# A change to a kernel

A Trainium2 kernel in raw Bass. Each change is traced through the code before it is run; then its result is given, and at the end why.

## The inputs

From the reference program:

~~~python
D_MODEL = 1024
BATCH = 1
SEQ = 256
DEPTH = 2
GRID_W = 64
CTX_LEN = 256
N_MIXERS = 4
HEAD_DIM = 64
ROPE_BASE = 10000.0
RMS_EPS = 1e-6
D_FF = ((8 * D_MODEL // 3 + 255) // 256) * 256
N_MOD = 6
DA_HEADS = D_MODEL // (2 * HEAD_DIM)
DA_VDIM = 2 * HEAD_DIM
Q_BLOCK = 128
SC_WIDTH = 3
WA_HEADS = D_MODEL // HEAD_DIM
WA_KV_HEADS = 4
WINDOW = 128
W_BLOCK = WINDOW
HG_EXPAND = 128
HG_HEADS = D_MODEL // HG_EXPAND
HG_DK = HG_EXPAND
HG_DV = D_MODEL // HG_HEADS
HG_FDIM = HG_HEADS * HG_DK
CHUNK = 64
DEPTH_2 = 1
SSD_EXPAND = 2
D_SSD = SSD_EXPAND * D_MODEL
SSD_HEADDIM = 64
SSD_HEADS = D_SSD // SSD_HEADDIM
SSD_GROUPS = 8
SSD_STATE = 128
SSD_CONV = 4
SSD_CHUNK = 128
D_XBC = D_SSD + 2 * SSD_GROUPS * SSD_STATE
POOL_WINDOWS = (2, 4, 8, 16)
POOL_GROUPS = len(POOL_WINDOWS)
D_POOL = D_MODEL
POOL_GDIM = D_POOL // POOL_GROUPS
N_BRANCHES = 2
SPLIT_OFFSETS = (D_SSD, D_SSD + D_XBC, D_SSD + D_XBC + SSD_HEADS, D_SSD + D_XBC + SSD_HEADS + D_POOL)
N_EXPERTS = 64
def setup_inputs(seed=0):
    out = dict(first_inputs(seed))
    for name, value in second_inputs(seed + 1).items():
        if name != "x":
            out[name + "_2"] = value
    return out
def setup_inputs(seed=0):
    import zlib
    import numpy as np
    out = dict(_drawn_inputs(seed))
    spreads = {}
    factors = {'norm2_g': 2.961,
     'da_subln_g': 3.337,
     'norm_mix_g_2': 4.364,
     'conv_b_2': 27.408,
     'D_skip_2': 48.008,
     'ssd_norm_g_2': 39.874,
     'pool_scale_2': 12.378,
     'final_norm_g_2': 7.665,
     'norm_ffn_g_2': 5.221,
     'router_bias_2': 3.98}
    for name, (base, spread) in spreads.items():
        noise = np.random.default_rng([zlib.crc32(name.encode()), seed]).standard_normal(out[name].shape)
        drawn = base * np.exp(spread * noise) if base else spread * noise
        out[name] = jnp.asarray(drawn.astype(out[name].dtype))
    for name, factor in factors.items():
        out[name] = (out[name] * factor).astype(out[name].dtype)
    return out
~~~

## The kernel

This version passes the check below. Parts that the changes do not touch are left out, as marked.

~~~python
import math
from contextlib import ExitStack
import numpy as np
import concourse.bass as bass
import concourse.mybir as mybir
F32 = mybir.dt.float32
F32R = mybir.dt.float32r
ALU = mybir.AluOpType
ACT = mybir.ActivationFunctionType
AX = mybir.AxisListType.X
P = 128
T = 256
D = 1024
KD = D // P
TILE = 1024
FF = 2816
KF = FF // P
NE = 64
EPS = 1e-6
BIG = 1e30
SMALLS = {}
CONSTS = {}
def _layout(table, parts):
    at = 0
    for name, n in parts:
        table[name] = (at, n)
        at += n
    return at
N_SMALL = _layout(SMALLS, [
    ("c", 8), ("c_ctx", 8), ("c_2", 8), ("ada_b0", 48), ("ada_b1", 48), ("b_ada_2", 48),
    ("norm1_g0", 8), ("norm1_g1", 8), ("norm2_g0", 8), ("norm2_g1", 8), ("final_g", 8),
    ("subln", 1), ("sc_conv", 24), ("norm_mix", 8), ("conv_w", 128), ("conv_b", 32),
    ("dskip", 16), ("ssd_g", 16), ("pool_scale", 8), ("norm_ffn", 8), ("final_g2", 8),
    ("dt_bias", 32), ("a_log", 32), ("router_bias", 64), ("lam", 256),
])
N_CONST = _layout(CONSTS, [("ident", P), ("triu", P), ("cos", T), ("sin", T), ("invw", 64)])
class Engine:
    def __init__(self, sem):
        self.sem = sem
        self.count = 0
        self.todo = []
        self.seen = {}
    def wait(self, *tokens):
        for tok in tokens:
            if tok is None:
                continue
            sem, value = tok
            if self.seen.get(sem.name, 0) < value:
                self.seen[sem.name] = value
                self.todo.append(lambda e, s=sem, v=value: e.wait_ge(s, v))
    def op(self, fn, *waits):
        self.wait(*waits)
        self.count += 1
        self.todo.append(lambda e: fn(e).then_inc(self.sem, 1))
        return (self.sem, self.count)
    def quiet(self, fn, *waits):
        self.wait(*waits)
        self.todo.append(fn)
    def run(self, e):
        for fn in self.todo:
            fn(e)
def program(nc, I, out, plan):
    ctx = ExitStack()
    with ctx:
        def sb(name, shape, dt=F32):
            return ctx.enter_context(nc.sbuf_tensor(name, shape, dt))
        def sem(name):
            return ctx.enter_context(nc.semaphore(name))
        banks = [ctx.enter_context(nc.psum_tensor(f"bank{i}", [P, 512], F32)) for i in range(8)]
        pe, act, dve, pool, sp = (Engine(sem(f"s_{n}")) for n in ("pe", "act", "dve", "pool", "sp"))
        NRAW = 4
        NASIS = 2
        NSPLIT = 4
        AHEAD = 2
        raw = [sb(f"raw{i}", [P, TILE]) for i in range(NRAW + NASIS)]
        whi = [sb(f"whi{i}", [P, TILE], F32R) for i in range(NSPLIT)]
        wlo = [sb(f"wlo{i}", [P, TILE], F32R) for i in range(NSPLIT)]
        RR = sb("RR", [P, 15360], F32R)
        small = sb("small", [P, N_SMALL])
        const = sb("const", [P, N_CONST])
        ones_d = sb("ones_d", [P, P])
        ones_h = sb("ones_h", [P, P])
        ones_1 = sb("ones_1", [P, 1])
        ones_g = sb("ones_g", [P, P])
        xT = sb("xT", [P, KD, T])
        nsq = sb("nsq", [P, KD, T])
        nr = sb("nr", [P, T])
        vecs = sb("vecs", [P, 392])
        arena = sb("arena", [P, 12480])
        work = sb("work", [P, 4096])
        def sm(name, a=0, b=None):
            o, n = SMALLS[name]
            return small[:, o + a:o + (n if b is None else b)]
        def cn(name, a=0, b=None):
            o, n = CONSTS[name]
            return const[:, o + a:o + (n if b is None else b)]
        ident, triu = cn("ident"), cn("triu")
        def ar(at, *shape):
            n = int(np.prod(shape))
            v = arena[:, at:at + n]
            if len(shape) == 2:
                v = v.rearrange("p (a b) -> p a b", a=shape[0])
            elif len(shape) == 3:
                v = v.rearrange("p (a b c) -> p a b c", a=shape[0], b=shape[1])
            return v
        class Pair:
            def __init__(self, at, nk, w):
                n = nk * w
                self.hi = RR[:, at:at + n].rearrange("p (k w) -> p k w", k=nk)
                self.lo = RR[:, at + n:at + 2 * n].rearrange("p (k w) -> p k w", k=nk)
            def part(self, a, b):
                q = Pair.__new__(Pair)
                q.hi, q.lo = self.hi[:, :, a:b], self.lo[:, :, a:b]
                return q
            def at(self, k):
                return self.hi[:, k, :], self.lo[:, k, :]
        free = [None] * 8
        turn = [0]
        active = [list(range(8))]
        held = set()
        def bank():
            while active[0][turn[0] % len(active[0])] in held:
                turn[0] += 1
            b = active[0][turn[0] % len(active[0])]
            turn[0] += 1
            pe.wait(free[b])
            free[b] = None
            return b
        raw_sem = [sem(f"s_raw{i}") for i in range(NRAW + NASIS)]
        raw_count = [0] * (NRAW + NASIS)
        raw_free = [()] * (NRAW + NASIS)
        n_raw = [0, 0]
        split_free = [None] * NSPLIT
        fetched = {}
        n_split = [0]
        n_taken = [0]
        order = []
        ready = {}
        def source(spec):
            name, lead, k0, k1, c0, c1 = spec[:6]
            w = I[name] if lead is None else I[name][lead]
            if name == "pool_w_2":
                return w.rearrange("g (k p) n -> p (g k) n", p=P)[:, k0:k1, c0:c1]
            return w[k0 * P:k1 * P, c0:c1].rearrange("(k p) n -> p k n", p=P)
        def fetch(n):
            k0, k1, c0, c1 = plan[n][2:6]
            kind = plan[n][6]
            ring = kind == "raw"
            i = NRAW + n_raw[ring] % NASIS if ring else n_raw[ring] % NRAW
            if raw_free[i] is None:
                return False
            n_raw[ring] += 1
            v = raw[i][:, 0:(k1 - k0) * (c1 - c0)].rearrange("p (k n) -> p k n", k=k1 - k0)
            src = source(plan[n])
            sp.wait(*raw_free[i])
# ... lines 156 to 160 left out
        def prepare(n):
            i, v, tok = fetched[n]
            k, w = v.shape[1], v.shape[2]
            q = n_split[0] % NSPLIT
            n_split[0] += 1
            hi = whi[q][:, 0:k * w].rearrange("p (k n) -> p k n", k=k)
            lo = wlo[q][:, 0:k * w].rearrange("p (k n) -> p k n", k=k)
            t = act.op(lambda e: e.activation(hi, v, ACT.Copy), tok, split_free[q])
            t2 = dve.op(lambda e: e.tensor_tensor(lo, v, hi.bitcast(F32), ALU.subtract), t, tok, split_free[q])
            raw_free[i] = (t, t2)
            ready[n] = (q, hi, lo, t2)
        pend = []
        def run_pend():
            todo = pend[:]
            pend.clear()
            for f in todo:
                f()
        def tile(name, lead, k0, k1, c0, c1, kind="split"):
# ... lines 179 to 182 left out
            if plan is None:
                run_pend()
                v = raw[0][:, 0:(k1 - k0) * (c1 - c0)].rearrange("p (k n) -> p k n", k=k1 - k0)
                return (0, v, v, None) if kind == "split" else (0, v, None)
            assert plan[n] == spec
            for ring in (0, 1):
                seen = 0
                for m in range(n, min(n + (3 if ring else 12), len(plan))):
                    if ring != (plan[m][6] == "raw"):
                        continue
                    seen += 1
                    if m not in fetched and (seen > AHEAD + 3 or not fetch(m)):
                        assert m > n
                        break
                    if plan[m][6] == "split" and seen <= AHEAD + 1 and m not in ready:
                        prepare(m)
            run_pend()
            return ready[n] if kind == "split" else fetched[n]
        def mm(o, lhsT, rhs, start, stop, **kw):
            pe.quiet(lambda e: e.matmul(o, lhsT, rhs, start=start, stop=stop, **kw))
        def mm_end(o, lhsT, rhs, start, stop, **kw):
            return pe.op(lambda e: e.matmul(o, lhsT, rhs, start=start, stop=stop, **kw))
        def chain(o, pairs, first=True, last=True):
            tok = None
            for i, (l, r, *w) in enumerate(pairs):
                pe.wait(*w)
                tok = (mm_end if i == len(pairs) - 1 else mm)(
                    o, l, r, first and i == 0, last and i == len(pairs) - 1)
            return tok
        def products(w, x, *tok):
            (wh, wl), (xh, xl) = w, x
            return [(wh, xh, *tok), (wh, xl), (wl, xh)]
        def split_into(pair, src, *waits):
            toks = []
            nk = src.shape[1]
            step = max(1, 512 // src.shape[2])
            for k in range(0, nk, step):
                e_ = min(k + step, nk)
                t = act.op(lambda e, k=k, e_=e_: e.activation(pair.hi[:, k:e_, :], src[:, k:e_, :], ACT.Copy), *waits)
                t = dve.op(lambda e, k=k, e_=e_: e.tensor_tensor(pair.lo[:, k:e_, :], src[:, k:e_, :],
                                                                 pair.hi[:, k:e_, :].bitcast(F32), ALU.subtract), t, *waits)
                toks += [t] * (e_ - k)
            return toks
        s_in = sem("s_in")
        s_small = sem("s_small")
# ... lines 228 to 235 left out
        t_ones = [pool.op(lambda e, m=m, v=v: e.memset(m[:, :], v))
                  for m, v in ((ones_1, 1.0), (ones_d, 1.0 / D), (ones_g, 1.0 / 256), (ones_h, 1.0 / P))]
        vec_at = [0]
        def vec(n):
            v = vecs[:, vec_at[0]:vec_at[0] + n]
            vec_at[0] += n
            assert vec_at[0] <= 392
            return v
        def silu_into(dst, src, *waits):
            return act.op(lambda e: e.activation(dst, src, ACT.Silu), *waits)
        cs3 = vec(24)
        t_c = silu_into(cs3, small[:, 0:24], t_in)
# ... lines 248 to 251 left out
        def ada(name, lead, c0, c1, conds, dst, bias, pe_steps, kind="raw"):
            nc_ = conds.shape[1]
            def half(i, k0, toks):
                r, v, tok = tile(name, lead, k0, k0 + 4, c0 + i * P, c0 + (i + 2) * P, kind)
                if k0 == 0:
# ... lines 257 to 259 left out
                if i // 2 in pe_steps:
# ... lines 261 to 266 left out
                    if k0 == 4:
                        rows = ada_acc[q][0:nc_, :]
                        t = act.op(lambda e: e.activation(rows, o, ACT.Copy), t, ada_used[q])
                        free[state["b"]] = t
                        late.append(lambda: last(i, q, t, rows, ident[0:nc_, 0:nc_], toks))
                else:
                    t = None
                    acc = ada_acc[q]
                    for k in range(4):
                        c = conds[:, 0, k0 + k:k0 + k + 1]
                        if k0 + k == 0:
                            t = dve.op(lambda e, c=c: e.tensor_scalar(acc[:, :], v[:, 0, :], c, None, ALU.mult),
                                       tok, t_c, ada_used[q])
                        else:
                            t = dve.op(lambda e, k=k, c=c: e.scalar_tensor_tensor(
                                out=acc[:, :], in0=v[:, k, :], scalar=c, in1=acc[:, :], op0=ALU.mult, op1=ALU.add),
# ... lines 283 to 287 left out
            state = {}
            def last(i, q, t, left, right, toks):
                pe.wait(t, t_ones[3], t_cn)
                b = bank()
                for j in range(2):
                    t = mm_end(banks[b][:, j * nc_:(j + 1) * nc_], left[:, j * P:(j + 1) * P], right, True, True)
                ada_used[q] = t
                src = banks[b][:, 0:2 * nc_].rearrange("p (j n) -> p j n", n=nc_)
                bb = bias[:, i:i + 2].rearrange("p (j o) -> p j o", o=1).to_broadcast([P, 2, nc_])
                free[b] = dve.op(lambda e: e.tensor_tensor(dst[:, i:i + 2, :], src, bb, ALU.add), t, t_in)
                toks.append(free[b])
# ... lines 299 to 302 left out
        def late_parts():
            todo = late[:]
            late.clear()
            for f in todo:
                f()
        def one_behind():
            late_parts()
            if behind:
                behind.pop(0)()
        def all_behind(n=0):
            while len(behind) > n:
                one_behind()
            late_parts()
        def scale_vec(dst, g, sc, *waits):
            return dve.op(lambda e: e.scalar_tensor_tensor(out=dst, in0=sc, scalar=1.0, in1=g,
                                                           op0=ALU.add, op1=ALU.mult), *waits)
        def rsqrt(v, y, u, *waits):
            t = act.op(lambda e: e.activation(y, v, ACT.Ln), *waits)
            t = act.op(lambda e: e.activation(y, y, ACT.Exp, scale=-0.5), t)
            t = dve.op(lambda e: e.scalar_tensor_tensor(out=u, in0=v, scalar=-0.5, in1=y, op0=ALU.mult, op1=ALU.mult), t)
            t = dve.op(lambda e: e.tensor_tensor(u, u, y, ALU.mult), t)
            return dve.op(lambda e: e.scalar_tensor_tensor(out=y, in0=u, scalar=1.5, in1=y, op0=ALU.add, op1=ALU.mult), t)
        def mean_sq(o, ones, nk, sq, *waits):
            pe.wait(t_ones[3], *waits)
            b = bank()
            t = chain(banks[b][:, 0:T], [(ones[:, :], sq[:, k, :]) for k in range(nk)])
            free[b] = dve.op(lambda e: e.tensor_scalar(o, banks[b][:, 0:T], EPS, None, ALU.add), t)
            return free[b]
        def norm_mod(src, a, sh, dst, *waits):
            return norm_apply(src, a, sh, dst, nr[:, :], norm_stats(src, nr[:, :], *waits))
        def norm_stats(src, nr, *waits):
            t = act.op(lambda e: e.activation(nsq[:, :, :], src, ACT.Square), *waits)
            t = mean_sq(nsq[:, 0, :], ones_d, KD, nsq, t)
            return rsqrt(nsq[:, 0, :], nr, nsq[:, 1, :], t)
        class MeanSq:
            def __init__(self):
                self.bank = None
                self.todo = []
            def add(self, k, src, *waits):
                if self.bank is None:
                    pe.wait(t_ones[3])
                    self.bank = bank()
                    held.add(self.bank)
                t = act.op(lambda e: e.activation(nsq[:, k, :], src, ACT.Square), *waits)
                self.todo.append((k, t))
                self.some(2)
            def some(self, keep):
                while len(self.todo) > keep:
                    k, t = self.todo.pop(0)
                    pe.wait(t)
                    self.tok = mm_end(banks[self.bank][:, 0:T], ones_d[:, :], nsq[:, k, :], k == 0, k == KD - 1)
            def rsqrt(self, nr):
                self.some(0)
                held.discard(self.bank)
                o = nsq[:, 0, :]
                b = self.bank
                t = free[b] = dve.op(lambda e: e.tensor_scalar(o, banks[b][:, 0:T], EPS, None, ALU.add), self.tok)
                return rsqrt(o, nr, nsq[:, 1, :], t)
        def norm_apply(src, a, sh, dst, nr, t, *waits):
# ... lines 362 to 380 left out
            return toks
        def project(name, lead, x, nk, consume, waits, c0=0, n=D, with_behind=True, flush=True):
            for cc in range(0, n, 256):
                bs = [bank(), bank()]
                for k0 in range(0, nk, 4):
                    k1 = min(k0 + 4, nk)
                    q, hi, lo, tw = tile(name, lead, k0, k1, c0 + cc, c0 + cc + 256)
                    for j in range(2):
                        pairs = []
                        for k in range(k0, k1):
                            cs = slice(j * P, (j + 1) * P)
                            pairs += products((hi[:, k - k0, cs], lo[:, k - k0, cs]), x.at(k), tw, waits[k])
                        t = chain(banks[bs[j]][:, 0:T], pairs, first=k0 == 0, last=k1 == nk)
                        if j == 1:
                            split_free[q] = t
                        if k1 == nk:
                            pend.append(lambda n=cc // P + j, b=bs[j], t=t: consume(n, b, t))
                    if k0 % 8 == 4 and with_behind:
                        one_behind()
            if flush:
                run_pend()
        def add_gated(g):
            ms = MeanSq()
            def consume(n, b, t):
                t = dve.op(lambda e: e.scalar_tensor_tensor(out=xT[:, n, :], in0=banks[b][:, 0:T],
                                                            scalar=g[:, n:n + 1], in1=xT[:, n, :],
                                                            op0=ALU.mult, op1=ALU.add), t)
                free[b] = t
                ms.add(n, xT[:, n, :], t)
            return consume, ms
# ... lines 411 to 413 left out
        def gated(pair, k, a, b, t_a, t_b, extra=None):
# ... lines 415 to 419 left out
            def finish(b, t_b):
                tb = dve.op(lambda e: e.tensor_tensor(tmp, b, tmp, ALU.mult), ta, t_b)
                t = tb
                if extra is not None:
                    t = dve.op(lambda e: e.tensor_tensor(tmp, tmp, extra[0], ALU.mult), tb, extra[1])
                q = Pair.__new__(Pair)
                q.hi, q.lo = pair.hi[:, k:k + n, :], pair.lo[:, k:k + n, :]
                toks = split_into(q, tmp, t)
                gate_used[i] = toks[-1]
                return tb, toks
            return ta, finish
        def ffn(layer, h, t_h, consume):
            hid = Pair(4096, KF, T)
            toks = []
# ... lines 434 to 436 left out
                    def take(n, b, t, half=half, c=c, fin=fin):
                        ps = banks[b][:, 0:T].rearrange("p (o t) -> p o t", o=1)
                        if half == 0:
                            free[b], f = gated(hid, 2 * c + n, ps, None, t, None)
                            fin.append(f)
                        else:
                            free[b], tk = fin[n](ps, t)
                            toks.extend(tk)
# ... lines 445 to 447 left out
        steps, toks = ada("ada_w", 0, 0, 2048, cs3[:, 0:16].rearrange("p (n k) -> p n k", n=2), mod0,
                          sm("ada_b0", 0, 16), range(8), "early")
# ... lines 450 to 471 left out
        t2 = dve.op(lambda e: e.tensor_copy(sh_c, mod0[:, 0:8, 1]), t_mod)
# ... lines 473 to 485 left out
        SWAP = [i ^ 16 for i in range(32)]
# ... lines 487 to 490 left out
        def rope(dst, src, t):
            i = n_rope[0] % 4
            n_rope[0] += 1
            a, b = rt[i], ru[i]
            t0 = act.op(lambda e: e.activation(a, src, ACT.Copy), t, rt_used[i])
            t1 = dve.op(lambda e: e.stream_shuffle(b, a, SWAP), t0)
            t1 = dve.op(lambda e: e.tensor_tensor(b, b, cn("sin"), ALU.mult), t1)
            t2 = dve.op(lambda e: e.tensor_tensor(a, a, cn("cos"), ALU.mult), t1)
            t3 = dve.op(lambda e: e.tensor_tensor(dst, a, b, ALU.add), t2)
            rt_used[i] = t3
            return t0, t3
        t_q = {}
        def take_q(n, b, t):
            free[b], t_q[n] = rope(qT[:, n, :], banks[b][:, 0:T], t)
# ... lines 505 to 550 left out
        LAM_INIT = 0.8 - 0.6 * math.exp(-0.3 * 0)
# ... lines 552 to 555 left out
        SCALE = 64 ** -0.5
# ... lines 557 to 582 left out
        def combine(u, ends):
            st = stat[:, (u % 4) * 8:(u % 4) * 8 + 8]
            t = dve.op(lambda e: e.reciprocal(st[:, 6:8], st[:, 4:6]), *ends)
            t1 = dve.op(lambda e: e.tensor_tensor(st[:, 7:8], st[:, 7:8], lamn, ALU.mult), t, t_lam)
            t2 = dve.op(lambda e: e.tensor_scalar(pexp[u % 2][0], pexp[u % 2][0], st[:, 6:7], None, ALU.mult), t)
            comb_tok[u] = dve.op(lambda e: e.scalar_tensor_tensor(
                out=pcomb[u % 2], in0=pexp[u % 2][1], scalar=st[:, 7:8], in1=pexp[u % 2][0],
                op0=ALU.mult, op1=ALU.add), t1, t2, evac_tok.get(("tr", u - 2)))
            comb_free[u % 2] = comb_tok[u]
# ... lines 592 to 608 left out
        def pv(h):
            pe.wait(evac_tok[2 * h], evac_tok[2 * h + 1])
            b = bank()
            t = chain(banks[b][:, 0:T], [(vv[:, kt, h * P:(h + 1) * P], pT[h % 2][:, kt, :]) for kt in range(4)])
            pT_free[h % 2] = t
            t_o[h] = act.op(lambda e: e.activation(oT[:, h, :], banks[b][:, 0:T], ACT.Copy), t)
            free[b] = t_o[h]
# ... lines 616 to 651 left out
        t_h = norm_apply(xT[:, :, :], a2, sh2, h, nr[:, :], t_res.rsqrt(nr[:, :]), t_a2)
# ... lines 653 to 660 left out
        t_h = norm_apply(xT[:, :, :], a1b, sh1, h, nr[:, :], t_res.rsqrt(nr[:, :]), t_a)
# ... lines 662 to 670 left out
        def take_cgate(n, b, t):
            free[b] = t_cg[n] = act.op(lambda e: e.activation(bzf[:, n, :], banks[b][:, 0:T], ACT.Copy), t, t_h[-1])
        def take_u(n, b, t):
            t = dve.op(lambda e: e.tensor_tensor(zp[:, n, 1:257], banks[b][:, 0:T], bzf[:, n, :], ALU.mult), t, t_cg[n])
            free[b] = t
            t = dve.op(lambda e: e.tensor_scalar(cv[:, n, :], zp[:, n, 0:256], scw[:, n:n + 1], None,
                                                 ALU.mult), t, t_z0)
            for q in range(1, 3):
                t = dve.op(lambda e, q=q: e.scalar_tensor_tensor(
                    out=cv[:, n, :], in0=zp[:, n, q:q + 256], scalar=scw[:, q * 8 + n:q * 8 + n + 1],
                    in1=cv[:, n, :], op0=ALU.mult, op1=ALU.add), t)
            t_cv[n] = t
        t_bz = []
        def take_b(n, b, t):
            t = dve.op(lambda e: e.tensor_tensor(bzf[:, n, :], banks[b][:, 0:T], cv[:, n, :], ALU.mult), t, t_cv[n])
            free[b] = t
            q = Pair.__new__(Pair)
            q.hi, q.lo = bz.hi[:, n:n + 1, :], bz.lo[:, n:n + 1, :]
            t_bz.extend(split_into(q, bzf[:, n:n + 1, :], t))
        project("sc_w_in", None, h, KD, take_cgate, t_h, D, flush=False)
        project("sc_w_in", None, h, KD, take_u, t_h, 2 * D, flush=False)
        project("sc_w_in", None, h, KD, take_b, t_h, 0, flush=False)
        consume, t_res = add_gated(g1b)
        project("sc_w_out", None, bz, KD, consume, t_bz)
        t_h = norm_apply(xT[:, :, :], a2b, sh2b, h, nr[:, :], t_res.rsqrt(nr[:, :]), t_a2)
        consume, t_res = add_gated(g2b)
        ffn(1, h, t_h, consume)
        all_behind()
        t_mod = toks2[23]
# ... lines 700 to 702 left out
        t_a2 = scale_vec(a2c, sm("norm_ffn"), sc2c, t_mod)
        t = norm_apply(xT[:, :, :], sm("final_g"), None, xT[:, :, :], nr[:, :], t_res.rsqrt(nr[:, :]))
        ms = MeanSq()
        for n in range(KD):
            ms.add(n, xT[:, n, :], t[n])
        t_h = norm_apply(xT[:, :, :], a1c, sh1, h, nr[:, :], ms.rsqrt(nr[:, :]), t_a)
        DTC, XPC, GTC = 6144, 6176, 7200
        xbc = ar(0, 32, T)
        xdt = ar(8192, 2, 2048)
        lt = ar(12288, 192)
        r, vdt, tok = tile("w_in_2", None, 0, KD, DTC, DTC + 32, "raw")
        pe.wait(tok, t_h[-1])
        b = bank()
        for m in range(2):
            t = chain(banks[b][:, m * 32:m * 32 + 32], [(nsq[:, k, m * P:(m + 1) * P], vdt[:, k, :]) for k in range(KD)])
        raw_free[r] = (t,)
        u_, dt_, a_ = (lt[:, i * 64:i * 64 + 64] for i in range(3))
# ... lines 720 to 724 left out
        free[b] = t
# ... lines 726 to 736 left out
        A_ = vec(32)
        t = act.op(lambda e: e.activation(A_, sm("a_log"), ACT.Exp))
        t = dve.op(lambda e: e.tensor_scalar(A_, A_, -1.0, None, ALU.mult), t)
        t_av = dve.op(lambda e: e.tensor_tensor(b3(a_), b3(dt_), bc(A_), ALU.mult), t, t_dt)
        praw = [work[:, i * 1024:i * 1024 + 259] for i in range(4)]
        pacc = [work[:, i * 1024 + 260:i * 1024 + 516] for i in range(4)]
        ptmp = [work[:, i * 1024 + 516:i * 1024 + 772] for i in range(4)]
        t_pad = [dve.op(lambda e, i=i: e.memset(praw[i][:, 0:3], 0.0), t_h[-1]) for i in range(4)]
        p_used = [t_pad[3]] * 4
        cw, cb = sm("conv_w"), sm("conv_b")
        t_xbc = {}
        def take_xbc(n, b, t):
# ... lines 749 to 758 left out
            finish_xbc()
            todo_xbc.append(lambda: t_xbc.__setitem__(n, silu_into(xbc[:, n, :], acc, t)))
        todo_xbc = []
        def finish_xbc(keep=1):
            while len(todo_xbc) > keep:
                todo_xbc.pop(0)()
            for n, t in t_xbc.items():
                p_used[n % 4] = t
        project("w_in_2", None, h, KD, take_xbc, t_h, 2048, 4096)
        finish_xbc(0)
        cs_ = u_
# ... lines 770 to 774 left out
        free[b] = t_cs
        nsf = nsq[:, :, :].rearrange("p k t -> p (k t)")
        Bt = nsf[:, 0:1024].rearrange("p (g n) -> p g n", g=8)
        t_xdt = {}
        for c in range(2):
            for q in range(4):
                b = bank()
                for j in range(4):
                    n = 4 * q + j
                    pe.wait(t_xbc[n])
                    o, i = banks[b][:, j * P:(j + 1) * P], xbc[:, n, c * P:(c + 1) * P]
                    t = pe.op(lambda e, o=o, i=i: e.transpose(o, i, ident))
                src = banks[b][:, :].rearrange("p (h d) -> p h d", d=64)
# ... lines 788 to 792 left out
        for q in range(2):
            b = bank()
            for j in range(4):
                g = 4 * q + j
                pe.wait(t_xbc[16 + g])
                o, i = banks[b][:, j * P:(j + 1) * P], xbc[:, 16 + g, 0:P]
                t = pe.op(lambda e, o=o, i=i: e.transpose(o, i, ident))
            t_Bt = act.op(lambda e, b=b, q=q: e.activation(
                Bt[:, 4 * q:4 * q + 4, :], banks[b][:, :].rearrange("p (g n) -> p g n", g=4), ACT.Copy), t)
            free[b] = t_Bt
        Rs = [work[:, i * 2048:i * 2048 + 512].rearrange("p (r l) -> p r l", r=4) for i in range(2)]
        Ex = [work[:, i * 2048 + 512:i * 2048 + 1024].rearrange("p (r l) -> p r l", r=4) for i in range(2)]
        Ce = [work[:, i * 2048 + 1024:i * 2048 + 1536].rearrange("p (r l) -> p r l", r=4) for i in range(2)]
        CBm = [work[:, i * 2048 + 1536:i * 2048 + 1664] for i in range(2)]
        xdec = [work[:, i * 2048 + 1664:i * 2048 + 1920] for i in range(2)]
        dec = vec(8)
        Sg = [nsf[:, 1024 + i * 256:1280 + i * 256] for i in range(2)]
        buf_free = [list(p_used), list(p_used)]
        sg_free = [None, None]
        y_tok = {}
        dsk = sm("dskip")
        def decays(u):
            g, c = divmod(u, 2)
            i = u % 2
            b = bank()
            for r in range(4):
                h = c * 32 + 4 * g + r
                t = mm_end(banks[b][:, r * P:(r + 1) * P], a_[:, h:h + 1].to_broadcast([P, P]), triu, True, True)
            tR = act.op(lambda e: e.activation(Rs[i], banks[b][:, :].rearrange("p (r l) -> p r l", r=4), ACT.Copy),
                        t, *buf_free[i])
            free[b] = tR
            pe.wait(t_xbc[16 + g], t_xbc[24 + g])
            b2 = bank()
            t = mm_end(banks[b2][:, 0:P], xbc[:, 16 + g, c * P:(c + 1) * P], xbc[:, 24 + g, c * P:(c + 1) * P], True, True)
            tCB = dve.op(lambda e: e.tensor_tensor(CBm[i], banks[b2][:, 0:P], triu, ALU.mult), t, *buf_free[i])
            free[b2] = tCB
            if c == 0:
                h0 = 4 * g
                d4 = dec[:, 4 * (g % 2):4 * (g % 2) + 4]
                t = dve.op(lambda e: e.tensor_tensor(d4, Rs[i][:, :, 127], cs_[:, h0:h0 + 4], ALU.subtract), tR, t_cs)
                t = act.op(lambda e: e.activation(d4, d4, ACT.Exp), t)
                xv = xdt[:, 0, h0 * 64:h0 * 64 + 256].rearrange("p (r d) -> p r d", r=4)
                db = d4.rearrange("p (r o) -> p r o", o=1).to_broadcast([P, 4, 64])
                xd = xdec[i].rearrange("p (r d) -> p r d", r=4)
                tX = dve.op(lambda e: e.tensor_tensor(xd, xv, db, ALU.mult), t, t_xdt[0, g // 2])
                tC = None
            else:
                t = act.op(lambda e: e.activation(Ce[i], Rs[i], ACT.Exp), tR)
                cb_ = xbc[:, 24 + g, P:2 * P].rearrange("p (o l) -> p o l", o=1).to_broadcast([P, 4, P])
                tC = dve.op(lambda e: e.tensor_tensor(Ce[i], Ce[i], cb_, ALU.mult), t)
                tX = None
            for r in range(4):
                h = c * 32 + 4 * g + r
                t = dve.op(lambda e, r=r, h=h: e.tensor_scalar(Ex[i][:, r, :], Rs[i][:, r, :], cs_[:, h:h + 1], 0.0,
                                                               ALU.subtract, ALU.min), tR, t_cs)
            t = act.op(lambda e: e.activation(Ex[i], Ex[i], ACT.Exp), t)
            mb = CBm[i].rearrange("p (o l) -> p o l", o=1).to_broadcast([P, 4, P])
            tE = dve.op(lambda e: e.tensor_tensor(Ex[i], Ex[i], mb, ALU.mult), t, tCB)
            return tE, tX, tC
        y_bank = {}
        def outputs(u, toks):
            g, c = divmod(u, 2)
            i = u % 2
            tE, tX, tC = toks
            if c == 0:
                y_bank[g] = (bank(), bank())
                bs = bank()
                pe.wait(tX, t_Bt)
                t = mm_end(banks[bs][:, 0:256], Bt[:, g, :], xdec[i], True, True)
                t_S = act.op(lambda e: e.activation(Sg[g % 2], banks[bs][:, 0:256], ACT.Copy), t, sg_free[g % 2])
                free[bs] = t_S
                y_tok["S", g] = t_S
            pe.wait(tE, t_xdt[c, g // 2], tC, y_tok["S", g] if c else None)
            for r in range(4):
                bk = banks[y_bank[g][r // 2]]
                o = bk[64 * (r % 2):64 * (r % 2) + 64, c * P:(c + 1) * P]
                h = 4 * g + r
                t = mm_end(o, xdt[:, c, h * 64:h * 64 + 64], Ex[i][:, r, :], True, c == 0)
                if c:
                    t = mm_end(o, Sg[g % 2][:, r * 64:r * 64 + 64], Ce[i][:, r, :], False, True)
            buf_free[i] = [t]
            if c:
                sg_free[g % 2] = t
                for j in range(2):
                    n = 2 * g + j
                    bb = y_bank[g][j]
                    free[bb] = y_tok[n] = dve.op(lambda e, n=n, bb=bb: e.scalar_tensor_tensor(
                        out=xbc[:, n, :], in0=xbc[:, n, :], scalar=dsk[:, n:n + 1], in1=banks[bb][:, 0:T],
                        op0=ALU.mult, op1=ALU.add), t)
        prev = None
        for u in range(17):
            cur = decays(u) if u < 16 else None
            if prev is not None:
                outputs(u - 1, prev)
            prev = cur
        t_scan = y_tok[15]
        yf = xbc[:, 0:16, :]
        zt = [work[:, i * 256:i * 256 + 256] for i in range(2)]
        zt_used = [t_scan, t_scan]
        def take_z(n, b, t):
            i = n % 2
            free[b] = t = act.op(lambda e: e.activation(zt[i], banks[b][:, 0:T], ACT.Silu), t, zt_used[i])
            zt_used[i] = y_tok[n] = dve.op(lambda e: e.tensor_tensor(yf[:, n, :], yf[:, n, :], zt[i], ALU.mult), t)
        project("w_in_2", None, h, KD, take_z, t_h, 0, 2048)
        ysq = ar(4096, 16, T)
        gv_ = nsq[:, :, :]
        gy_ = ar(8192, 8, T)
        gu_ = ar(10240, 8, T)
        gg = sm("ssd_g")
        yT = Pair(4096, 16, T)
        def group_norm():
            for g in range(8):
                t = act.op(lambda e, g=g: e.activation(ysq[:, 2 * g:2 * g + 2, :], yf[:, 2 * g:2 * g + 2, :], ACT.Square),
                           y_tok[2 * g + 1])
                tm = mean_sq(gv_[:, g, :], ones_g, 2, ysq[:, 2 * g:2 * g + 2, :], t)
            t = rsqrt(gv_, gy_, gu_, tm)
            toks = []
            for n in range(0, 16, 2):
                for j in (n, n + 1):
                    t2 = dve.op(lambda e, j=j: e.scalar_tensor_tensor(out=yf[:, j, :], in0=yf[:, j, :],
                                                                      scalar=gg[:, j:j + 1], in1=gy_[:, j // 2, :],
                                                                      op0=ALU.mult, op1=ALU.mult), t)
                q = Pair.__new__(Pair)
                q.hi, q.lo = yT.hi[:, n:n + 2, :], yT.lo[:, n:n + 2, :]
                toks += split_into(q, yf[:, n:n + 2, :], t2)
            return toks
        t_y = group_norm()
        pp = [work[:, 512 + i * 1024:512 + i * 1024 + 272] for i in range(2)]
        pq = [[work[:, 512 + i * 1024 + 272:512 + i * 1024 + 544], work[:, 512 + i * 1024 + 544:512 + i * 1024 + 816]]
              for i in range(2)]
        pooled = ar(4096, KD, T)
        mixf = ar(6144, KD, T)
        mixp = Pair(0, KD, T)
        pz = [pool.op(lambda e, i=i: e.memset(pp[i][:, 0:16], 0.0), t_scan) for i in range(2)]
        pp_used = [pz[1], pz[1]]
        t_pool = {}
        def take_xp(n, b, t):
            i = n % 2
            t = act.op(lambda e: e.activation(pp[i][:, 16:272], banks[b][:, 0:T], ACT.Copy), t, pp_used[i])
            free[b] = t
            src, w, q = pp[i], 1, 0
            for step in range(n // 2 + 1):
                dst = pq[i][q]
                t = pool.op(lambda e, src=src, dst=dst, w=w: e.tensor_tensor(
                    dst[:, 2 * w:272], src[:, 2 * w:272], src[:, w:272 - w], ALU.add), t)
                src, w, q = dst, 2 * w, 1 - q
            g = n // 2
            iw = cn("invw", g * 16, g * 16 + 16)
            dst = pq[i][q]
            t0 = pool.op(lambda e: e.tensor_tensor(dst[:, 16:32], src[:, 16:32], iw, ALU.mult), t, t_cn)
            t = pool.op(lambda e: e.tensor_scalar(dst[:, 32:272], src[:, 32:272], 0.5 ** (g + 1), None, ALU.mult), t)
            t = pool.op(lambda e: e.tensor_tensor(pooled[:, n, :], dst[:, 16:272], pp[i][:, 16:272], ALU.subtract),
                        t0, t, t_y[-1])
            pp_used[i] = t_pool[n] = t
        project("w_in_2", None, h, KD, take_xp, t_h, XPC, 1024, flush=False)
        gts = ar(8192, 16, T)
        t_gt = {}
        def take_gt(n, b, t):
            v = gts[:, n, :]
            free[b] = t_gt[n] = act.op(lambda e: e.activation(v, banks[b][:, 0:T], ACT.Sigmoid), t, t_y[-1])
        project("w_in_2", None, h, KD, take_gt, t_h, GTC, 2048, flush=False)
        psc = sm("pool_scale")
        t_mx = []
        for n in range(8):
            g, j = divmod(n, 2)
            if n % 4 == 0:
                r, vp, tok = tile("pool_w_2", None, n, n + 4, 0, 256, "raw")
                pe.wait(tok)
            pe.wait(t_pool[2 * g], t_pool[2 * g + 1])
            b = bank()
            t = chain(banks[b][:, 0:T], [(vp[:, 2 * g + k - n // 4 * 4, j * P:(j + 1) * P], pooled[:, 2 * g + k, :]) for k in range(2)])
            t1 = dve.op(lambda e, n=n, b=b: e.tensor_scalar(mixf[:, n, :], banks[b][:, 0:T], psc[:, n:n + 1], None,
                                                            ALU.mult), t)
            free[b] = t1
            q = Pair.__new__(Pair)
            q.hi, q.lo = mixp.hi[:, n:n + 1, :], mixp.lo[:, n:n + 1, :]
            t_mx += split_into(q, mixf[:, n:n + 1, :], t1)
            raw_free[r] = (t,)
        t_m1 = {}
        def take_ssd(n, b, t):
            free[b] = t_m1[n] = dve.op(lambda e: e.tensor_tensor(gts[:, n, :], banks[b][:, 0:T], gts[:, n, :], ALU.mult),
                                       t, t_gt[n])
        project("w_br_ssd_2", None, yT, 16, take_ssd, t_y, flush=False)
        t_m2 = []
        mix = Pair(4096, KD, T)
        def take_pool(n, b, t):
            t = dve.op(lambda e: e.tensor_tensor(gts[:, 8 + n, :], banks[b][:, 0:T], gts[:, 8 + n, :], ALU.mult),
                       t, t_gt[8 + n])
            free[b] = t
            t = dve.op(lambda e: e.tensor_tensor(gts[:, n, :], gts[:, n, :], gts[:, 8 + n, :], ALU.add), t, t_m1[n])
            q = Pair.__new__(Pair)
            q.hi, q.lo = mix.hi[:, n:n + 1, :], mix.lo[:, n:n + 1, :]
            t_m2.extend(split_into(q, gts[:, n:n + 1, :], t))
        project("w_br_pool_2", None, mixp, KD, take_pool, t_mx, flush=False)
        consume, t_res = add_gated(g1c)
        project("w_out_2", None, mix, KD, consume, t_m2)
        t_u = norm_apply(xT[:, :, :], a2c, sh2c, h, nr[:, :], t_res.rsqrt(nr[:, :]), t_a2)
        r, vr, tok = tile("w_router_2", None, 0, KD, 0, 64, "raw")
        pe.wait(tok, t_u[-1])
        wT = ar(1024, T)[0:64, :]
        b = bank()
        for m in range(2):
            t = chain(banks[b][:, m * 64:m * 64 + 64], [(nsq[:, k, m * P:(m + 1) * P], vr[:, k, :]) for k in range(KD)])
        raw_free[r] = (t,)
        lg = banks[b][:, 0:128]
# ... lines 998 to 1010 left out
        free[b] = t
# ... lines 1012 to 1016 left out
        def route(m, t):
# ... lines 1018 to 1023 left out
            m3 = three(m8[:, m, :], 8)
            gs, gvm, gmm, tp = (v[:, m * 8:m * 8 + 8] for v in (gsc, gv, gmk, top))
            t2 = dve.op(lambda e: e.tensor_tensor(gs, m3[:, :, 0], m3[:, :, 1], ALU.add), tg)
            t2 = dve.op(lambda e: e.max(gvm, gs), t2)
            t2 = dve.op(lambda e: e.memset(gvm[:, 4:8], BIG), t2)
            t2 = dve.op(lambda e: e.match_replace(gmm, gvm, gs, -BIG), t2)
            t2 = dve.op(lambda e: e.tensor_tensor(gmm, gmm, gs, ALU.not_equal), t2)
            gb = gmm.rearrange("p (g o) -> p g o", o=1).to_broadcast([P, 8, 8])
            t3 = dve.op(lambda e: e.tensor_scalar(gs, gmm, 1.0, BIG, ALU.subtract, ALU.mult), t2)
            t2 = dve.op(lambda e: e.tensor_tensor(three(mk, 8), three(cm, 8), gb, ALU.mult), t2)
            gsb = gs.rearrange("p (g o) -> p g o", o=1).to_broadcast([P, 8, 8])
            t2 = dve.op(lambda e: e.tensor_tensor(three(mk, 8), three(mk, 8), gsb, ALU.add), t2, t3)
            t2 = dve.op(lambda e: e.max(tp, mk), t2)
            rp = rpl[:, m * 64:m * 64 + 64]
            t2 = dve.op(lambda e: e.match_replace(rp, tp, mk, -3e30), t2)
            t2 = dve.op(lambda e: e.tensor_tensor(rp, rp, mk, ALU.not_equal), t2)
            t2 = dve.op(lambda e: e.tensor_tensor(wm, rp, sm_, ALU.mult), t2)
            dm = den[:, m:m + 1]
            t2 = dve.op(lambda e: e.tensor_reduce(dm, wm, AX, ALU.add), t2)
            t2 = dve.op(lambda e: e.reciprocal(dm, dm), t2)
            t2 = dve.op(lambda e: e.tensor_scalar(wm, wm, dm, 2.5, ALU.mult, ALU.mult), t2)
            pe.wait(t2)
            return pe.op(lambda e: e.transpose(banks[bw][0:64, m * P:(m + 1) * P], wm, ident))
        t_wt = [route(m, t) for m in range(2)]
        t_wT = act.op(lambda e: e.activation(wT, banks[bw][0:64, 0:T], ACT.Copy), t_wt[1])
        free[bw] = t_wT
        for b in range(4, 8):
            pe.wait(free[b])
        active[0] = [0, 1, 2, 3]
        hidE = [Pair(4096 + i * 1024, 2, T) for i in range(2)]
        wrow = [ar(1280 + i * 256, T) for i in range(2)]
        hid_used = [t_u[-1], t_u[-1]]
        wrow_used = [None, None]
        acc = [banks[4 + n // 2][:, (n % 2) * T:(n % 2) * T + T] for n in range(8)]
        def shared_bank(todo):
            for n, (o, l, x, st, en, w) in enumerate(todo):
                pe.wait(*w)
                (pe.op if n == len(todo) - 1 else pe.quiet)(
                    lambda e, o=o, l=l, x=x, st=st, en=en: e.matmul(o, l, x, start=st, stop=en, skip_group_check=True))
            return (pe.sem, pe.count)
        def expert_in(i):
            q = i % 2
            extra = None
            names = ("ws_gate_2", "ws_up_2") if i == 0 else ("we_gate_2", "we_up_2")
            lead = None if i == 0 else i - 1
            if i:
                bw = bank()
# ... lines 1071 to 1076 left out
            for name in names:
                b = bank()
                for k0 in (0, 4):
                    sq, hi, lo, tw = tile(name, lead, k0, k0 + 4, 0, 256)
                    todo = []
                    for j in range(2):
                        for k in range(4):
                            cs = slice(j * P, (j + 1) * P)
                            for m, (l, x, *w) in enumerate(products((hi[:, k, cs], lo[:, k, cs]), h.at(k0 + k),
                                                                    tw, t_u[k0 + k])):
                                todo.append((banks[b][:, j * T:(j + 1) * T], l, x, k0 + k + j + m == 0,
                                             k0 + k == 7 and m == 2, w))
                    t = split_free[sq] = shared_bank(todo)
                ps = three(banks[b][:, :], 2)
                if fin is None:
                    act.wait(hid_used[q])
                    dve.wait(hid_used[q])
                    free[b], fin = gated(hidE[q], 0, ps, None, t, None, extra)
                else:
                    free[b], toks = fin(ps, t)
            wrow_used[q] = toks[-1]
            return toks
        def expert_out(i, t_hid, first, last):
            q = i % 2
            for n0 in (0, 4):
                sq, hi, lo, tw = tile("ws_down_2" if i == 0 else "we_down_2", None if i == 0 else i - 1, 0, 2,
                                      n0 * P, n0 * P + 512)
                todo = []
                for n in range(n0, n0 + 4):
                    for k in range(2):
                        cs = slice((n - n0) * P, (n - n0 + 1) * P)
                        for m, (l, x, *w) in enumerate(products((hi[:, k, cs], lo[:, k, cs]), hidE[q].at(k), tw, t_hid[k])):
                            todo.append((acc[n], l, x, first and k == 0 and m == 0 and n % 2 == 0,
                                         last and k == 1 and m == 2, w))
                t = split_free[sq] = shared_bank(todo)
            hid_used[q] = t
            return t
        prev = None
        for i in range(NE + 2):
            cur = expert_in(i) if i <= NE else None
            if prev is not None:
                t_acc = expert_out(i - 1, prev, i == 1, i == NE + 1)
# ... lines 1119 to 1125 left out
        s_out = sem("s_out")
        sp.quiet(lambda e: e.dma_start(out.rearrange("(k p) t -> p k t", p=P), nsq[:, :, :]).then_inc(s_out, 16), t)
        sp.wait((s_out, 16))
        if plan is None:
# ... lines 1130 to 1136 left out
def _cols(v):
    return np.ascontiguousarray(v.reshape(-1, P).T)
# ... lines 1139 to 1151 left out
def kernel(**inputs):
# ... lines 1153 to 1176 left out
    for _ in range(2):
        nc = bacc.Bacc("TRN2", target_bir_lowering=False, num_devices=1)
        I = {k: nc.dram_tensor(f"in_{k}", v.shape, F32, kind="ExternalInput").ap() for k, v in arrays.items()}
        out = nc.dram_tensor("out_0", (D, T), F32, kind="ExternalOutput").ap()
# ... lines 1181 to 1184 left out
~~~

## The check

Each version is built for the chip and then run in the instruction-level simulator with its race detector on. The run must end, and the outputs must be finite and agree with the reference within bounds. A version can fail by a data race, a semaphore race, a deadlock, NaN or inf, wrong values, a read of memory that it has not written, or a refusal by the build. The simulator fills memory that was never written with NaN and refuses most reads of bytes that still belong to an earlier tile.

## Change 1, to the kernel above

~~~diff
--- before.py
+++ after.py
@@ -75,7 +75,7 @@
         raw = [sb(f"raw{i}", [P, TILE]) for i in range(NRAW + NASIS)]
         whi = [sb(f"whi{i}", [P, TILE], F32R) for i in range(NSPLIT)]
         wlo = [sb(f"wlo{i}", [P, TILE], F32R) for i in range(NSPLIT)]
-        RR = sb("RR", [P, 15360], F32R)
+        low = sb("low", [P, 4096], F32R)
         small = sb("small", [P, N_SMALL])
         const = sb("const", [P, N_CONST])
         ones_d = sb("ones_d", [P, P])
@@ -88,6 +88,15 @@
         vecs = sb("vecs", [P, 392])
         arena = sb("arena", [P, 12480])
         work = sb("work", [P, 4096])
+        top_scope = ctx.enter_context(ExitStack())
+        upper = []
+        def new_top(name, dt):
+            top_scope.close()
+            upper[:] = [top_scope.enter_context(nc.sbuf_tensor(name, [P, 11264], dt))]
+            return upper[0]
+        new_top("top_1", F32R)
+        def rr(at, n):
+            return low[:, at:at + n] if at + n <= 4096 else upper[0][:, at - 4096:at - 4096 + n]
         def sm(name, a=0, b=None):
             o, n = SMALLS[name]
             return small[:, o + a:o + (n if b is None else b)]
@@ -106,8 +115,8 @@
         class Pair:
             def __init__(self, at, nk, w):
                 n = nk * w
-                self.hi = RR[:, at:at + n].rearrange("p (k w) -> p k w", k=nk)
-                self.lo = RR[:, at + n:at + 2 * n].rearrange("p (k w) -> p k w", k=nk)
+                self.hi = rr(at, n).rearrange("p (k w) -> p k w", k=nk)
+                self.lo = rr(at + n, n).rearrange("p (k w) -> p k w", k=nk)
             def part(self, a, b):
                 q = Pair.__new__(Pair)
                 q.hi, q.lo = self.hi[:, :, a:b], self.lo[:, :, a:b]
@@ -856,6 +865,7 @@
             tE, tX, tC = toks
             if c == 0:
                 y_bank[g] = (bank(), bank())
+                held.update(y_bank[g])
                 bs = bank()
                 pe.wait(tX, t_Bt)
                 t = mm_end(banks[bs][:, 0:256], Bt[:, g, :], xdec[i], True, True)
@@ -876,47 +886,59 @@
                 for j in range(2):
                     n = 2 * g + j
                     bb = y_bank[g][j]
-                    free[bb] = y_tok[n] = dve.op(lambda e, n=n, bb=bb: e.scalar_tensor_tensor(
+                    held.discard(bb)
+                    free[bb] = ty = dve.op(lambda e, n=n, bb=bb: e.scalar_tensor_tensor(
                         out=xbc[:, n, :], in0=xbc[:, n, :], scalar=dsk[:, n:n + 1], in1=banks[bb][:, 0:T],
                         op0=ALU.mult, op1=ALU.add), t)
+                    y_tok[n] = dve.op(lambda e, n=n: e.tensor_tensor(yf[:, n, :], yf[:, n, :], zs[:, n, :], ALU.mult),
+                                      ty, t_z[n])
+                sq = ysq[g % 2]
+                y_sq[g] = act.op(lambda e: e.activation(sq, yf[:, 2 * g:2 * g + 2, :], ACT.Square), y_tok[2 * g + 1],
+                                 sq_used[g % 2])
+        yf = xbc[:, 0:16, :]
+        flat = new_top("top_2", F32)
+        zs = flat[:, 0:4096].rearrange("p (k t) -> p k t", k=16)
+        ysq = [flat[:, 8192 + i * 512:8704 + i * 512].rearrange("p (k t) -> p k t", k=2) for i in range(2)]
+        gv_ = flat[:, 9216:11264].rearrange("p (k t) -> p k t", k=8)
+        t_z, y_sq, t_gv = {}, {}, {}
+        sq_used = [None, None]
+        def take_z(n, b, t):
+            free[b] = t_z[n] = act.op(lambda e: e.activation(zs[:, n, :], banks[b][:, 0:T], ACT.Silu), t)
+        def group_mean(g):
+            t_gv[g] = mean_sq(gv_[:, g, :], ones_g, 2, ysq[g % 2], y_sq[g])
+            sq_used[g % 2] = t_gv[g]
         prev = None
         for u in range(17):
             cur = decays(u) if u < 16 else None
+            if u % 2 == 0 and u < 16:
+                g = u // 2
+                project("w_in_2", None, h, KD, lambda n, b, t, g=g: take_z(2 * g + n, b, t), t_h, 256 * g, 256, flush=False)
+            if u % 2 or u == 16:
+                run_pend()
             if prev is not None:
                 outputs(u - 1, prev)
+            if u >= 3 and u % 2 == 1:
+                group_mean((u - 3) // 2)
             prev = cur
+        group_mean(7)
         t_scan = y_tok[15]
-        yf = xbc[:, 0:16, :]
-        zt = [work[:, i * 256:i * 256 + 256] for i in range(2)]
-        zt_used = [t_scan, t_scan]
-        def take_z(n, b, t):
-            i = n % 2
-            free[b] = t = act.op(lambda e: e.activation(zt[i], banks[b][:, 0:T], ACT.Silu), t, zt_used[i])
-            zt_used[i] = y_tok[n] = dve.op(lambda e: e.tensor_tensor(yf[:, n, :], yf[:, n, :], zt[i], ALU.mult), t)
-        project("w_in_2", None, h, KD, take_z, t_h, 0, 2048)
-        ysq = ar(4096, 16, T)
-        gv_ = nsq[:, :, :]
         gy_ = ar(8192, 8, T)
         gu_ = ar(10240, 8, T)
         gg = sm("ssd_g")
+        new_top("top_3", F32R)
         yT = Pair(4096, 16, T)
-        def group_norm():
-            for g in range(8):
-                t = act.op(lambda e, g=g: e.activation(ysq[:, 2 * g:2 * g + 2, :], yf[:, 2 * g:2 * g + 2, :], ACT.Square),
-                           y_tok[2 * g + 1])
-                tm = mean_sq(gv_[:, g, :], ones_g, 2, ysq[:, 2 * g:2 * g + 2, :], t)
-            t = rsqrt(gv_, gy_, gu_, tm)
-            toks = []
-            for n in range(0, 16, 2):
+        t_y = []
+        def group_norm(q):
+            gs = slice(2 * q, 2 * q + 2)
+            t = rsqrt(gv_[:, gs, :], gy_[:, gs, :], gu_[:, gs, :], t_gv[2 * q + 1], t_scan)
+            for n in range(4 * q, 4 * q + 4, 2):
                 for j in (n, n + 1):
                     t2 = dve.op(lambda e, j=j: e.scalar_tensor_tensor(out=yf[:, j, :], in0=yf[:, j, :],
                                                                       scalar=gg[:, j:j + 1], in1=gy_[:, j // 2, :],
                                                                       op0=ALU.mult, op1=ALU.mult), t)
-                q = Pair.__new__(Pair)
-                q.hi, q.lo = yT.hi[:, n:n + 2, :], yT.lo[:, n:n + 2, :]
-                toks += split_into(q, yf[:, n:n + 2, :], t2)
-            return toks
-        t_y = group_norm()
+                p = Pair.__new__(Pair)
+                p.hi, p.lo = yT.hi[:, n:n + 2, :], yT.lo[:, n:n + 2, :]
+                t_y.extend(split_into(p, yf[:, n:n + 2, :], t2))
         pp = [work[:, 512 + i * 1024:512 + i * 1024 + 272] for i in range(2)]
         pq = [[work[:, 512 + i * 1024 + 272:512 + i * 1024 + 544], work[:, 512 + i * 1024 + 544:512 + i * 1024 + 816]]
               for i in range(2)]
@@ -942,9 +964,12 @@
             t0 = pool.op(lambda e: e.tensor_tensor(dst[:, 16:32], src[:, 16:32], iw, ALU.mult), t, t_cn)
             t = pool.op(lambda e: e.tensor_scalar(dst[:, 32:272], src[:, 32:272], 0.5 ** (g + 1), None, ALU.mult), t)
             t = pool.op(lambda e: e.tensor_tensor(pooled[:, n, :], dst[:, 16:272], pp[i][:, 16:272], ALU.subtract),
-                        t0, t, t_y[-1])
+                        t0, t, t_scan)
             pp_used[i] = t_pool[n] = t
-        project("w_in_2", None, h, KD, take_xp, t_h, XPC, 1024, flush=False)
+        for q in range(4):
+            project("w_in_2", None, h, KD, lambda n, b, t, q=q: take_xp(2 * q + n, b, t), t_h, XPC + 256 * q, 256,
+                    flush=False)
+            group_norm(q)
         gts = ar(8192, 16, T)
         t_gt = {}
         def take_gt(n, b, t):
~~~

### Trace

1. The hunks in order.
- `RR` (15360 columns) becomes `low` (4096 columns, F32R).
- `new_top` closes the previous 11264-column tensor and allocates another: `top_1` F32R, `top_2` F32, `top_3` F32R. `rr(at, n)` picks low or upper.
- `Pair` builds its views through `rr`.
- `outputs`: the two y banks enter `held`, and are discarded at c == 1. The product with `zs` and the square into `ysq[g % 2]` are added there.
- The z projection moves into the scan loop, 256 columns per even u. `group_mean` is interleaved, and `gv_` moves from `nsq` to `top_2`.
- `group_norm(q)` handles four chunks, between the xp projections.
- The pool subtraction waits `t_scan` instead of `t_y[-1]`.

2. Space and views. 4096 + 11264 = 15360 columns, so nothing grows. The printed pairs include `Pair(4096, KF, T)`, with hi at 4096..9728 and lo at 9728..15360, giving upper 0..5632 and 5632..11264; `Pair(4096, 16, T)`, giving upper 0..4096 and 4096..8192; and `Pair(0, KD, T)`, wholly low. None straddles 4096. Pairs in unprinted lines cannot be traced here. `top_scope` is its own ExitStack, so `close()` frees only the one tensor and the next has the same byte size. The only printed allocations after it are semaphores.

3. Deferred emission. Engine closures run at the end, when `top_1` and `top_2` are already closed. Does a view lose its memory? The views are formed while their tensor is open. `gv_`, a `top_2` view, is read by `group_norm` after `top_3` opens. Bytes matter here: `gv_` is flat 9216..11264, while `yT` covers 0..8192 of `top_3`. The next pairs printed, `mix` (upper 0..4096) and `hidE` (upper 0..2048), stay below 9216 too. The content survives, provided the allocator returns the same base or at least static addresses. The Trainium skill does not say how the builder treats a view used after its scope has closed, so a small risk stays.

4. dtypes. `ysq` is F32 and is the moving operand beside `ones_g`, also F32: `mean_sq` passes `sq[:, k, :]` for k = 0, 1, and the view is `[P, 2, 256]`. `yT` is F32R in `top_3`, written by `split_into` before the matmuls. `zs` is only read by VectorE. All are SBUF operands of legal engines.

5. Loop by hand, z. At u = 0, `decays(0)` takes two banks, and `project(... 256 * g, 256)` takes two and leaves two consumers in `pend`. At u = 1, `decays(1)` takes two banks and `run_pend()` issues `take_z(0)` and `take_z(1)`. Then `outputs(0)` takes y0, y1 and bs. At u = 2, `decays(2)` takes two banks, project takes two, and `outputs(1)` needs `t_z[0]` and `t_z[1]`, both present. At u = 14 the projection is g = 7, consumed at u = 15. At u = 16 `outputs(15)` reads `t_z[14]` and `t_z[15]`. The lambda binds `g=g`, so late binding does not bite.

6. Can a bank be handed out while its consumer is pending? `bank()` sets `free[b] = None`, so a reissued pending bank would have no wait. Between the project at even u and `run_pend` at u + 1, only `decays(u + 1)` asks for banks, two of them. At most two banks are held (y, c = 0 to c = 1). The y banks of group g are released in `outputs(2g + 1)`, and the next pair is taken one iteration later. In a middle case (u = 8), y banks of g = 3 are held, decays takes two, project takes two: six distinct banks of eight. The rotation visits them in turn and skips held ones. At u = 9, decays takes the remaining two; the pending pair is not reached before `run_pend`. Then y takes two, bs one and `group_mean` one, each with its `free` set. Closed by `held.update(y_bank[g])` and the early `run_pend()`.

7. Is the y bank's accumulation disturbed? The PSUM page of the Trainium skill says `first_mm` clears written bits only over the same bank and quadrants. The start matmul at c = 1 clears bits, not the finished c = 0 data. The matmuls inserted between go to other banks. The pair start=True then start=False per r stays adjacent in order.

8. Means. `group_mean((u - 3) // 2)`: u = 3 gives 0, whose `y_sq[0]` came at u = 2; u = 9 gives 3, set at u = 8; u = 15 gives 6, set at u = 14; after the loop 7, set at u = 16. Slot reuse: `y_sq[2]` at u = 6 waits `sq_used[0]`, set at u = 3 to the VectorE op that follows the PE reads. `sq` and `g` are locals of each `outputs` call.

9. Overwriting old upper bytes. `take_z` writes `zs` on ScalarE after a PE token. The PE stream is in order, so earlier reads of ffn's `hid` are complete, and its VectorE readers preceded those matmuls through their tokens. The first `ysq` writes wait `y_tok`, which follows PE completion. `gv_` is written after the PE token of its own mean. All ordered.

10. `yf` in place: the first op writes `xbc[:, n]` with token `ty`. The z product waits `ty` and `t_z[n]`, the square waits `y_tok[2g + 1]`, a later op of the same engine, so it covers 2g. The gain write in `group_norm` waits `t`, which descends from `t_gv[2q + 1]` and hence from the squares of groups 2q and 2q + 1. The earlier PE transposes of `xbc[:, n]` are covered by the PE token before `ty`.

11. `gy_` (arena 8192..10240) and `gu_` (10240..12288) lie on `xdt`. `rsqrt(..., t_gv[2 * q + 1], t_scan)` puts the ScalarE write after `y_tok[15]`, which follows the last PE read of `xdt`. The `gu_` write follows in VectorE order with a wait. The `yT.hi` write lands on `zs`, last read before `t_scan`. `yT.lo` at upper 4096..8192 touches neither `ysq` nor `gv_`.

12. The weakened pool wait. `pooled` is arena 4096..6144, formerly the squares, now only B chunks of `xbc`. Their readers are the CB matmuls and transposes on PE, before the PE token `t_scan` descends from. The C chunks at 6144..8192, read also by `tC`, belong to `mixf`, written later by VectorE. The new `t_scan` is `y_tok[15]`, so the dropped `t_y[-1]` guarded nothing that remains.

13. `t_y` as a growing list: `take_gt` reads `t_y[-1]` when called. Its first call is after `group_norm(3)`, so it covers every read of `gy_`/`gu_` before `gts` overwrites 8192..12288. Length: each `split_into` yields 2 tokens, 8 calls, 16 in ascending order, which matches `waits[k]` for nk = 16. `take_xp` consumers left by q are run in the next project's `tile()`; `group_norm` takes no bank, so the two pending banks are safe.

14. Work buffers. Removing `zt` removes its writes at 0..512. `pp` memsets wait `t_scan`, after every read of `Rs`, `Ex`, `Ce`, `xdec`. Sg and Bt in `nsq` are no longer overwritten by `gv_`; the next writer is `MeanSq.add`, after much later PE tokens.

15. Deadlock. Every token waited on exists when its waiter is recorded, so queues cannot form a cycle. The tile order is re-recorded by the planning pass over the same code. `split_free[q]` is still set before a slot is prepared again: at most three prepared beyond the one in use, against NSPLIT = 4.

16. Forecast. No unordered access, missing writer or bank clash was found. The riskiest new access is the `group_norm` read of `gv_` from the closed `top_2`; the line that places it at flat 9216..11264, above `yT`, closes it. What remains is how the builder treats overlapping scoped tensors and unseen pairs. A pass is expected.

Verdict before the run: it passes the check (chance of passing: 85 in 100).

### Result

The version passed the check.

## Why change 1 passed

A near version failed with a data race:

~~~text
PsumBankConflict: PSUM bank conflict (core 0): Activation READ(bank4) and the earlier PE WRITE(bank4) both use PSUM bank 4, partitions 0-31, and nothing orders them: the earlier instruction is PE instruction #6258 and engine Activation is only synchronized with PE instructions through #6222.
Prior Instruction I-18558 :  PE Matmult out=[dt.float32@bank4_set:[[512, 128], [1, 256]]] in=[dt.float32r@low_set+1792:[[4096, 128], [1, 256]], dt.float32r@wlo3_set+768:[[1024, 128], [1, 128]]] start_tensor_calc=False stop_tensor_calc=True tile_size=(128, 128) tile_position=(0, 0)  update:S[s_pe]++1
[cut]
~~~

From that version to this one:

~~~diff
--- before.py
+++ after.py
@@ -914,5 +914,5 @@
                 g = u // 2
                 project("w_in_2", None, h, KD, lambda n, b, t, g=g: take_z(2 * g + n, b, t), t_h, 256 * g, 256, flush=False)
-            if u == 16:
+            if u % 2 or u == 16:
                 run_pend()
             if prev is not None:
~~~

The weakest place is bank rotation in the scan. `bank()` sets `free[b] = None`, and a z bank awaiting `take_z` is not in `held`. Only its consumer, still in `pend`, would give it a token. The deciding rule is therefore the code's: consumers must be emitted before their bank comes round again.

In the near version, `run_pend()` did not run at odd u before 16. Counting from project g = 0's banks p0 and p1, `decays(1)` takes two, `outputs(0)` three and `decays(2)` one more, then p0. Project g = 1 then starts on p1. Its first `tile()` emits the old `take_z` reads, while PE writes p1 with no wait on them.

The message fits. The PE write has `low_set+1792` and `wlo3_set+768`, a closing j = 0 chain, and Activation was synchronized only through #6222. The gap to #6258 is 36, three chains of twelve matmuls, so #6222 is likely the CB matmul just before the projection. The Activation reader's id is cut, so `take_z` is likely, not named.

With `if u % 2 or u == 16:` the reads are emitted after only `decays(u + 1)` has asked for two banks, and `free[b]` orders every later owner. The skill's PSUM page makes same-bank, same-quadrant overlap between PE and ScalarE a hardware error. The near version was not run on a chip.

The trace in hindsight. The forecast was right, and step 6 decided it: it named `free[b] = None` and the early `run_pend()`, the call that the near version skips at odd u.

One detail in step 6 is false: "At u = 9, decays takes the remaining two". At u = 7 the y pair, `bs` and the mean take four banks; u = 8 takes the other four. Rotation then returns to the g = 3 y pair, released by `outputs(7)`, so `decays(9)` takes those. The pending pair stays untouched either way.

Step 3 left the treatment of closed scopes open, and step 2 left pairs in unprinted lines; the pass settles both for the build and simulator only. The iteration numbers of step 8 and the 16 tokens of step 13 hold on recount.

To carry over. When a projection with deferred consumers is interleaved with other users of a rotating bank allocator, count the bank requests between its last matmul and the emission of its consumers, and check that the rotation cannot reach a bank whose release token is not yet recorded.
